# A change to a kernel

A Trainium2 kernel in raw Bass. Each change is traced through the code before it is run; then its result is given, and at the end why.

## The inputs

From the reference program:

~~~python
D_MODEL = 1024
BATCH = 1
SEQ = 256
DEPTH = 2
HEAD_DIM = 64
CHUNK = 64
FOX_HEADS = 4
FOX_BLOCK = 128
GLA_HEADS = 4
GLA_LOWRANK = 16
GLA_TAU = 16.0
RET_HEADS = 4
ROPE_THETA = 10000.0
SSD_HEADS = 8
SSD_GROUPS = 2
SSD_STATE = 64
SSD_CONV = 4
SSD_INNER = SSD_HEADS * HEAD_DIM
SSD_CONV_CH = SSD_INNER + 2 * SSD_GROUPS * SSD_STATE
FOX_W = FOX_HEADS * HEAD_DIM
GLA_W = GLA_HEADS * HEAD_DIM
RET_W = RET_HEADS * HEAD_DIM
N_BRANCH = 4
FFN_HIDDEN = ((8 * D_MODEL + 3 * 256 - 1) // (3 * 256)) * 256
NORM_EPS = 1e-6
IN_SPLITS = (FOX_W, FOX_W, FOX_W, FOX_HEADS,
             GLA_W, GLA_W, GLA_W, GLA_LOWRANK, GLA_W,
             RET_W, RET_W, RET_W, RET_W,
             SSD_INNER, SSD_CONV_CH, SSD_HEADS,
             N_BRANCH * D_MODEL)
N_IN = sum(IN_SPLITS)
N_BRANCHES = 4
BRANCH_WIDTH = D_MODEL // N_BRANCHES
MOBA_HEADS = 4
MOBA_HEAD_DIM = BRANCH_WIDTH // MOBA_HEADS
MOBA_BLOCK = 256
MOBA_TOPK = 3
Q_BLOCK = 128
CONV_WIDTH = 3
DIFF_HEADS = 4
def setup_inputs(seed=0):
    out = dict(first_inputs(seed))
    for name, value in second_inputs(seed + 1).items():
        if name != "x":
            out[name + "_2"] = value
    return out
def setup_inputs(seed=0):
    import zlib
    import numpy as np
    out = dict(_drawn_inputs(seed))
    spreads = {}
    factors = {'fox_qn': 3.825,
     'fox_kn': 5.695,
     'gla_norm': 2.858,
     'ret_norm': 2.851,
     'ssd_conv_b': 3.059,
     'diff_lambda_2': 2.89,
     'ssd_norm': 2.985,
     'diff_subln_g_2': 3.668,
     'pool_scale_2': 2.999,
     'ffn_norm_g_2': 2.861}
    for name, (base, spread) in spreads.items():
        noise = np.random.default_rng([zlib.crc32(name.encode()), seed]).standard_normal(out[name].shape)
        drawn = base * np.exp(spread * noise) if base else spread * noise
        out[name] = jnp.asarray(drawn.astype(out[name].dtype))
    for name, factor in factors.items():
        out[name] = (out[name] * factor).astype(out[name].dtype)
    return out
~~~

## The kernel

This version passes the check below. Parts that the changes do not touch are left out, as marked.

~~~python
import math
from contextlib import ExitStack
import numpy as np
import concourse.bass as bass
from concourse import mybir
F32 = mybir.dt.float32
F32R = mybir.dt.float32r
I32 = mybir.dt.int32
U32 = mybir.dt.uint32
ALU = mybir.AluOpType
ACT = mybir.ActivationFunctionType
AX = mybir.AxisListType.X
P = 128
D = 1024
S = 256
KT = D // P
NT = S // P
# ... lines 18 to 22 left out
NE = 8
MORE = (2 * S) // (P + 1)
JOBS = NE + MORE + 1
FB = 256
# ... lines 27 to 55 left out
    at = 0
# ... lines 57 to 61 left out
    return np.eye(P, dtype=np.float32)
# ... lines 63 to 78 left out
def parameter_block(v):
# ... lines 80 to 88 left out
    half = lambda m: np.concatenate([twice(m), none(1)], 2)
# ... lines 90 to 99 left out
    at, out = 0, []
# ... lines 101 to 123 left out
def block_chunks(wa, wb, wd):
    J = wa.shape[1] // FB
    both = np.concatenate([wa.reshape(D, J, FB), wb.reshape(D, J, FB)], 2).reshape(D, J * 2 * FB)
# ... lines 127 to 177 left out
def program(nc, a, out, stop=99):
    ctx = ExitStack()
    with ctx:
# ... lines 181 to 186 left out
        def sb(name, shape, dtype=F32, at=None):
            size = int(np.prod(shape[1:])) * 4
            if at is None:
                at = top[0]
                top[0] += size + (-size) % 32
                assert top[0] <= base + room, (name, top[0] - base, room)
            return nc.alloc_sbuf_tensor_at(name, shape, dtype, offset=at)
        ring_at = top[0]
# ... lines 195 to 202 stand in the diff
        g_at = top[0]
        gates = sb("gates", [P, NT, 4096])
# ... lines 205 to 211 left out
        rstd_row = sb("rstd_row", [P, S], at=u_at + 9216)
# ... lines 213 to 220 stand in the diff
        rope_t = sb("rope_t", [P, 3, NT, 8, 32], at=g_at + 8192)
        sq = sb("sq", [P, NT, 512], at=g_at + 16384)
        fgain = sb("fgain", [P, D], at=g_at + 16384)
        NC = max(v[0] + v[1] for v in CST.values())
        cst = sb("cst", [P, NC])
        def C(name, lo_=0, n=None):
            at, w = CST[name]
            return cst[:, at + lo_:at + (w if n is None else lo_ + n)]
# ... lines 229 to 239 left out
        nstat = sb("nstat", [P, 8])
# ... lines 241 to 250 left out
        E = sb("E", [P, 6, 256])
# ... lines 252 to 311 left out
        jobpos, jobgate = jobtab[:, 0:NT], jobtab[:, NT:2 * NT]
# ... lines 313 to 328 left out
        hnorm = sb("hnorm", [P, NT, D], at=g_at + 20480)
# ... lines 330 to 333 left out
        bank = [ctx.enter_context(nc.psum_tensor(f"bank{i}", [P, 512], F32)) for i in range(8)]
        X = [4, 5, 6, 7]
# ... lines 336 to 339 left out
        def sem(name):
            return ctx.enter_context(nc.semaphore(name))
        full = [sem(f"bank_full{i}") for i in range(8)]
        free = [sem(f"bank_free{i}") for i in range(8)]
# ... lines 344 to 352 left out
        par2_loaded, rows_out, bias_in, fgain_in, stored = (sem(n) for n in
            ("par2_loaded", "bias_rows_out", "bias_in", "final_gain_in", "stored"))
        narrow_loaded, tiles_set = sem("narrow_loaded"), sem("constant_tiles_set")
        tri_ready = sem("triangles_ready")
        strips_zeroed = sem("strips_zeroed")
        angles_ready, rot_ready, rates_ready = sem("angles_ready"), sem("rotary_ready"), sem("rates_ready")
        lam_summed, lam_exp = sem("lambda_sums"), sem("lambda_exp")
        first_in = [sem(f"first_weights_in{i}") for i in range(3)]
        first_hi, first_lo = sem("first_weights_hi"), sem("first_weights_lo")
        norm_rstd, norm_h, norm_hi = sem("norm_rstd"), sem("norm_rows"), sem("norm_hi")
        silu_done, ghi_done = sem("silu_done"), sem("gated_hi")
        first_block_done, side_ready, gate_scaled, product_ready, glo_done = (sem(n) for n in
            ("first_channels_done", "remainder_products_out", "gate_scaled", "gated_product_ready", "gated_lo"))
        diag_ready = sem("rstd_diagonal_ready")
        route_m, route_e = sem("route_max"), sem("route_exp")
        chosen_ready, routed = sem("chosen_ready"), sem("routed")
        router_rounded, router_split = sem("router_rounded"), sem("router_split")
        rows_gained = sem("rows_gained")
        pick_ready = sem("pick_ready")
        gather_hi = sem("gather_hi")
        normal_out, slots_zeroed, places_ready, slots_filled = (sem(n) for n in
# ... lines 374 to 379 stand in the diff
        dve_link, act_link, pool_link = sem("vector_link"), sem("scalar_link"), sem("pool_link")
        STEPS = dict(z_abs=1, z_log=1, decay=1, fox_ss=1, fox_rstd=1, fox_qn=1, z_hi=1, z_lo=1, rows_hi=1, kq_hi=8, cb_lo=1, fox_exp=4, fox_p=4,
                     gla_prod=1, gla_p=4, gate_tanh=2, br_ss=3, br_rstd=3, y_gla=1, y_ret=1, rope=1, ret_decay=4,
                     conv_out=3, conv_tanh=3, xbc=3, ssd_x=1, ssd_e=8, ssd_p=8, ssd_dx=2, z_tanh=1, y_ssd=1,
                     y_hi=5, merged=8, whole=4, m_hi=4,
                     moba_exp=4, moba_p=4, conv_in=1, dif_exp=8, dif_p=4, kq2_hi=4, y_split=1, d_ss=1, d_rstd=1, y_dif=1, y_conv=1,
                     y_hi_b=4, merged_b=8, whole_b=4, m_hi_b=4)
        T = {name: sem(name) for name in STEPS}
        def at(name, l, n=1):
# ... lines 389 to 407 left out
        def claim(key, *banks, streamed=False):
            for b in banks:
                uses[b] += 1
                USE[key, b] = uses[b]
                if not streamed:
                    fulls[b] += 1
                    FULL[key, b] = fulls[b]
# ... lines 415 to 424 left out
        for k in phases:
# ... lines 426 to 460 left out
            else:
                J = FFJ[k[0]]
                FFB[k] = ffb
                if k[0] == "moe":
# ... lines 465 to 469 left out
                    for j in range(J):
                        claim((k, "U", j), j % 2, streamed=True)
                        if j == J - 1:
                            claim((k, "next"), 2, 3)
                        claim((k, "T", j), j % 2)
                    claim((k, "D"), X[0], X[1], streamed=True)
                    JU, JF = [m - n for m, n in zip(uses, u0)], [m - n for m, n in zip(fulls, f0)]
                    HALF[k, "last"] = len(HALF) + 1
# ... lines 478 to 484 stand in the diff
                        claim((k, "U", j), 0, 1, 2, 3, streamed=True)
                    claim((k, "R"), X[3])
                    claim((k, "D"), *X, streamed=True)
                    HALF[k, "D"] = len(HALF) + 1
                    c += 3 * J
                    ffb += 2 * J
                    last_x = [(b, USE[(k, "D"), b] + 1) for b in X]
        END = c
        READY = dict(zip(phases, XREADY))
# ... lines 494 to 498 left out
        def use(key, b):
            return USE[key, b]
        def ev(key, b):
            return USE[key, b] + 1
        def fl(key, b):
            return FULL[key, b]
        def ybank(k, i):
            return X[i % 4] if k[0] == "mix1" else X[2] if i in (0, 2) else X[3]
        def yrow(k, kt, part):
            if k[0] == "mix2" and kt > 1:
                return yrows[kt // 2 - 1][part][:, kt % 2, :]
# ... lines 510 to 515 stand in the diff
            u0(0, 0, 0)
            u1(0, 0, 1)
# ... lines 518 to 543 left out
        def job_walk(eng, J, first, last, u0, tr, u1, dn, behind, late, after=lambda j: None):
# ... lines 545 to 571 left out
        def each_job(eng, job):
            job(0, True, False)
            eng.wait_ge(routed, 1)
            nj = eng.value_load(jobs_i[0:1, MORE + 1:MORE + 2], min_val=NE, max_val=NE + MORE)
            end = eng.value_load(jobs_i[0:1, MORE + 2:MORE + 3], min_val=NE - 1, max_val=NE + MORE - 1)
            with eng.Fori(1, end) as e:
                job(e, False, False)
            job(end, False, True)
            return nj
        block = ctx.enter_context(nc.Block())
        @block.sync
        def _(sp):
# ... lines 584 to 595 left out
            for c in range(END - 2):
                if c == 2:
                    sp.dma_start(cst[:, :], a["cst"]).then_inc(cst_loaded, 16)
# ... lines 599 to 605 left out
            def job(e, expert, before):
# ... lines 607 to 610 left out
            sp.wait_ge(routed, 1)
            nj = sp.value_load(jobs_i[0:1, MORE + 1:MORE + 2], min_val=NE, max_val=NE + MORE)
            with sp.Fori(1, NE) as e:
                job(e, e, e - 1)
            with sp.If(nj > NE):
                with sp.Fori(NE, nj) as e:
                    before, expert = (sp.value_load(jobs_i[0:1, bass.ds(e - NE + i, 1)], min_val=0, max_val=NE - 1) for i in range(2))
                    job(e, expert, before)
# ... lines 619 to 627 stand in the diff
            ident = ident_t[:, :]
            def tr(dst, src):
# ... lines 630 to 687 left out
            def norm(k, tiles):
# ... lines 689 to 699 left out
            def rest_of_norm(k):
                key = ("norm", k[1], k[0])
                pe.wait_ge(free[X[1]], ev(key, X[1]))
                if READY[key] is not None:
                    norm(key, (2, 3))
# ... lines 705 to 958 left out
            def mixer(k):
# ... lines 960 to 1016 left out
                for pos in range(2 * nb):
                    n, half = divmod(pos, 2)
# ... lines 1019 to 1062 left out
            def feed_forward(k, J):
                c0 = CH[k]
                def up(j, it, c, half):
                    if j == 0:
                        for i in (2, 3) if half else (0,):
                            pe.wait_ge(free[X[i]], ev(("norm", k[1], k[0]), X[i]))
                    s, h = (c0 + c) % RAW, (c0 + c) % HI
# ... lines 1070 to 1097 stand in the diff
                        pe.wait_ge(free[b], use((k, "R"), b))
                        pe.wait_ge(diag_ready, DENSE[k] + 1)
                        for t in range(NT):
                            last = mm(bank[b][:, t * P:t * P + P], C("ones"), diag[:, t, :], start=True, stop=True)
                        last.then_inc(full[b], 1)
                def down(j, it, c):
                    if j == 0:
                        for b in X:
                            pe.wait_ge(free[b], use((k, "D"), b))
                    pe.wait_ge(glo_done, FFB[k] + 2 * j + 2 + 4 * it)
                    gh, gl = gated(j)
# ... lines 1109 to 1114 stand in the diff
                for i in range(2):
                    b = 2 + i
                    pe.wait_ge(free[b], use((k, "gather"), b))
                    for m in range(4):
                        for t in range(NT):
                            last = mm(bank[b][:, m * P:m * P + P], hrow[:, t, (4 * i + m) * P:(4 * i + m + 1) * P],
                                      pick[:, t, :], start=t == 0, stop=t == NT - 1)
                    last.then_inc(full[b], 1)
            def scatter(k, J, nj):
                last = nj - 1
                def turned():
                    b = X[2]
                    pe.wait_ge(pick_ready, 2)
                    pe.wait_ge(free[b], use((k, "turned"), b))
# ... lines 1129 to 1140 stand in the diff
                s, h = c % RAW, c % HI
                pe.wait_ge(lo_ready, c + 1 + 6 * it + 3 * J * e)
                def part(m, n):
                    dst, first, final = bank[X[n]][:, :], j == 0 and m == 0, j == J - 1 and m == 1
                    w = slice(m * 1024 + n * 512, m * 1024 + n * 512 + 512)
                    mm(dst, ghi[:, m, j % 2, :], hi[:, h, w], start=first, stop=False)
                    mm(dst, glo[:, m, j % 2, :], hi[:, h, w], start=False, stop=False)
                    return mm(dst, ghi[:, m, j % 2, :], lo[:, s, w], start=False, stop=final)
# ... lines 1149 to 1154 stand in the diff
                        between()
                last.then_inc(w_used, 1)
            def expert_job(k, J, e, first, last):
                c0, per = CH[k] - 1, 3 * J
                def up(j, it, c, half):
                    b = j % 2
                    if half == 0:
                        pe.wait_ge(free[b], use((k, "U", j), b) + 2 * it + JU[b] * e)
                    if j == 0:
                        pe.wait_ge(free[2 + half], ev((k, "gather"), 2 + half) + JU[2 + half] * e)
# ... lines 1165 to 1190 left out
                def down(j, it, c):
# ... lines 1192 to 1194 left out
                    down_rows(k, J, j, it, c, e, None if j == J - 1 else e,
                              between=(lambda: turn_block(J - 1, 0)) if last and j == J - 2 else lambda: None)
# ... lines 1197 to 1199 left out
            for k, ready in zip(phases, XREADY):
# ... lines 1201 to 1207 left out
                else:
                    b = X[0]
                    pe.wait_ge(router_split, 1)
                    for kt in range(KT):
                        if kt % 2 == 0:
                            pe.wait_ge(free[X[kt // 2]], ev(("norm", k[1], "moe"), X[kt // 2]))
                        o = bank[b][0:NE, 0:S]
                        mm(o, router_hi[:, kt, :], xhi[:, kt, :], start=kt == 0, stop=False)
# ... lines 1216 to 1226 stand in the diff
                    for o, m in ((8, "triu"), (16, "ones")):
# ... lines 1228 to 1233 stand in the diff
        @block.scalar
        def _(act):
            links = [0]
            def link(ins):
                links[0] += 1
                ins.then_inc(act_link, 1)
                act.wait_ge(act_link, links[0])
            def go(dst, src, f, **kw):
                return nc.scalar.activation(dst, src, f, **kw)
            def conv(c, it=0, eo=0, per=0):
                if c >= END and not per:
                    return
                act.wait_ge(raw_full[c % RAW], 16 * (c // RAW + 1) + 16 * it + 16 * (per // RAW) * eo)
                if c >= HI:
                    act.wait_ge(w_used, c - HI + 1 + 6 * it + per * eo)
                go(hi[:, c % HI, :], raw[:, c % RAW, :], ACT.Copy).then_inc(hi_ready, 1)
            def conv_first(i):
                act.wait_ge(first_in[i] if i < 3 else raw_full[0], 16)
                w = slice(512 * i, 512 * i + 512)
                go(hi[:, 0, w], raw[:, 0, w], ACT.Copy).then_inc(first_hi if i < 3 else hi_ready, 1)
# ... lines 1254 to 1260 left out
            def norm(k, n, ready):
                def squares():
# ... lines 1263 to 1266 left out
                    for t in range(NT):
                        last[:] = [go(hnorm[:, t, :] if k[2] == "moe" else hrow[:, t, :], x[:, t, :], ACT.Square,
                                  accum_out=nstat[:, t:t + 1])]
                last = []
                def scale():
# ... lines 1272 to 1288 left out
                between = n > 0 and k[2] != "moe"
# ... lines 1290 to 1316 left out
            def softmax_exp(key, b, h, dst, done):
                act.wait_ge(free[b], ev(key, b))
                go(dst[:, 0:P], dst[:, 0:P], ACT.Exp, scale=-1.0, bias=small[:, 16 + 2 * h:17 + 2 * h], accum_out=small[:, 32 + h:33 + h])
                go(dst[:, P:3 * P], dst[:, P:3 * P], ACT.Exp, scale=-1.0, bias=small[:, 17 + 2 * h:18 + 2 * h],
                   accum_out=small[:, 36 + h:37 + h]).then_inc(done, 1)
            def evac(key, b, dst, src, f=ACT.Copy, **kw):
                go(dst, src, f, **kw).then_inc(free[b], 1)
            def gemm_out(k, n):
# ... lines 1325 to 1327 left out
                for t in range(NT):
# ... lines 1329 to 1331 left out
                    else:
                        o = (n - mixb) * 512
                        evac((k, "gemm", n), b, gates[:, t, o:o + 512], bank[b][:, :], ACT.Tanh,
                             scale=nstat[:, 6 + t:7 + t])
# ... lines 1336 to 1490 left out
            def round_merged(k, half):
                for i in (2 * half, 2 * half + 1):
                    b = mbank(k, i)
                    wait_full((k, "mT", i), b)
                    go(mhi[:, 2 * i:2 * i + 2, :], bank[b][:, :].rearrange("p (j t) -> p j t", j=2), ACT.Copy,
                       scale=0.5).then_inc(T["m_hi" if k[0] == "mix1" else "m_hi_b"], 1)
            def mixer(k):
# ... lines 1498 to 1517 left out
                if first:
                    for i in range(1, ny):
                        round_y(k, i)
                    for j in range(4 * ny):
                        if j % 4 == 0:
                            conv(c + j // 4 + 2)
# ... lines 1524 to 1526 left out
                for i in range(4):
                    conv(c + i + 2)
                    if i == 1:
                        round_merged(k, 1)
# ... lines 1531 to 1537 stand in the diff
                        else:
                            act.wait_ge(w_used, c0 + c + 1 + 6 * it)
# ... lines 1540 to 1545 stand in the diff
                    if j == J - 1:
                        rounded(j, it)
                def rounded(j, it):
                    for m in range(2):
                        act.wait_ge(product_ready, FFB[k] + 2 * j + m + 1 + 4 * it)
                        go(gated(j)[0][:, m, :, :].rearrange("p t n -> p (t n)"), gprod[:, m, :], ACT.Copy).then_inc(ghi_done, 1)
# ... lines 1552 to 1555 left out
            def gathered(k, e):
                for i in range(2):
                    b = 2 + i
                    act.wait_ge(full[b], fl((k, "gather"), b) + JF[b] * e)
                    go(xhi[:, 4 * i:4 * i + 4, 0:P], bank[b][:, :].rearrange("p (m n) -> p m n", m=4), ACT.Copy).then_inc(gather_hi, 1)
            def rows_done(k, J, o, e, by_half=False, halves=(0, 1)):
                for n in halves:
                    if by_half and n == 0:
# ... lines 1564 to 1570 stand in the diff
                    if not (last and j == J - 2):
                        conv(c0 + c + 2, it, e, per)
                def up_done(j, it, c):
                    conv(c0 + c + 2, it, e, per)
# ... lines 1575 to 1578 left out
                def turn(j, it):
                    b = j % 2
                    act.wait_ge(full[b], fl((k, "T", j), b) + it + JF[b] * e)
                    go(ghi[:, :, j % 2, :], bank[b][:, 0:FB].rearrange("p (a b) -> p a b", a=2), ACT.Copy).then_inc(ghi_done, 1)
# ... lines 1583 to 1593 left out
            eps1, eps2 = epst[:, 0:1], epst[:, 1:2]
# ... lines 1595 to 1599 left out
            for k, ready in zip(phases, XREADY):
# ... lines 1601 to 1607 left out
                else:
                    def normalised(t):
                        act.wait_ge(rows_gained, t + 1)
                        go(hnorm[:, t, :], hrow[:, t, :], ACT.Copy, scale=nstat[:, 4 + t:5 + t]).then_inc(rows_normal, 1)
# ... lines 1612 to 1614 left out
                    normalised(1)
                    gathered(k, 0)
# ... lines 1617 to 1627 stand in the diff
        def _(dve):
            links = [0]
            V = nc.vector
            def link(ins):
                links[0] += 1
                ins.then_inc(dve_link, 1)
                dve.wait_ge(dve_link, links[0])
            def conv(c, it=0, eo=0, per=0):
                if c >= END and not per:
                    return
                dve.wait_ge(hi_ready, c + 1 + 6 * it + per * eo)
                V.tensor_tensor(lo[:, c % RAW, :], raw[:, c % RAW, :], hi[:, c % HI, :].bitcast(F32),
                                ALU.subtract).then_inc(lo_ready, 1)
            def conv_first(i):
# ... lines 1642 to 1646 left out
                V.tensor_tensor(lo[:, 0, w], raw[:, 0, w], hi[:, 0, w].bitcast(F32), ALU.subtract).then_inc(first_lo if i < 3 else lo_ready, 1)
            def lo_tiles(b, hi_sem, hi_val, i, gain, row=lambda kt, part: (xhi, xlo)[part][:, kt, :]):
# ... lines 1649 to 1656 left out
            def add_to_x(k, n):
# ... lines 1658 to 1665 left out
                for t in range(NT):
                    b, xx = banks[2 * n + t], x[:, t, n * 512:n * 512 + 512]
                    V.tensor_tensor(xx, bank[b][:, :], xx, ALU.add).then_inc(free[b], 1)
            def norm(k, n, before=None):
# ... lines 1670 to 1672 left out
                if f is None:
                    moe = phases[-1][0] == "moe"
                    if not moe:
                        dve.wait_ge(norm_rstd, n + 1)
                    dve.wait_ge(fgain_in, 16)
# ... lines 1678 to 1684 stand in the diff
                if f == "moe":
                    dve.wait_ge(router_rounded, 1)
                    V.tensor_tensor(router_lo[:, :, :], router[:, :, :], router_hi[:, :, :].bitcast(F32), ALU.subtract).then_inc(router_split, 1)
                col = (lambda kt: cols1[:, l, kt:kt + 1]) if f == "mix1" else (lambda kt: cols1[:, l, 8 + kt:9 + kt]) if f == "ffn1" \
                    else (lambda kt: cols2[:, l, kt:kt + 1]) if f == "mix2" else (lambda kt: cols2[:, l, 8 + kt:9 + kt])
                if f == "moe":
                    conv(CH[f, l] + 1)
# ... lines 1692 to 1695 left out
                if n > 0 and f == "mix1":
                    dve.wait_ge(narrow_rounded, l + 1)
                    V.tensor_tensor(wsm_lo[:, l], wsm[:, l], wsm_hi[:, :, :].bitcast(F32), ALU.subtract).then_inc(narrow_split, 1)
# ... lines 1699 to 1725 left out
            def maxima(key, b, h, dst, near, far):
                wait_full(key, b)
                V.tensor_tensor_reduce(out=dst[:, 0:P], in0=bank[b][:, 0:P], in1=near, scale=-1.0, scalar=BIG, op0=ALU.add, op1=ALU.min,
                                       accum_out=small[:, 16 + 2 * h:17 + 2 * h])
                V.tensor_tensor_reduce(out=dst[:, P:3 * P], in0=bank[b][:, P:3 * P], in1=far, scale=-1.0, scalar=BIG, op0=ALU.add, op1=ALU.min,
                                       accum_out=small[:, 17 + 2 * h:18 + 2 * h]).then_inc(free[b], 1)
# ... lines 1732 to 1773 left out
            def convolved(k, i):
                l = k[1]
                dve.wait_ge(T["conv_tanh"], at("conv_tanh", l, i + 1))
                xx = E[:, 2 * i:2 * i + 2, :]
# ... lines 1778 to 2106 left out
            def feed_forward(k, J):
# ... lines 2108 to 2111 left out
                def up_done(j, it, c):
# ... lines 2113 to 2118 left out
                    def scaled(m):
                        for i, dst in ((2 * m + 1, gprod), (2 * m, silu)):
# ... lines 2121 to 2132 stand in the diff
                        dve.wait_ge(free[b], ev((k, "R"), b))
                        scaled(0)
                    scaled(1)
                    if j == J - 1:
                        products(j, it)
                def products(j, it):
# ... lines 2139 to 2141 left out
                    for m in range(2):
                        dve.wait_ge(ghi_done, f0 + 2 * j + m + 1 + 4 * it)
                        gh, gl = (part[:, m, :, :].rearrange("p t n -> p (t n)") for part in gated(j))
                        V.tensor_tensor(gl, gprod[:, m, :], gh.bitcast(F32), ALU.subtract).then_inc(glo_done, 1)
# ... lines 2146 to 2148 left out
                def up_begun(j, it, c):
                    conv(c0 + c + 2, it)
                    if j == 0:
                        dve.wait_ge(norm_rstd, NORMS["norm", k[1], k[0]] + 1)
                        for t in range(NT):
                            last = V.tensor_scalar(diag[:, t, :], ident_t[:, :], nstat[:, 4 + t:5 + t], None, ALU.mult)
                        last.then_inc(diag_ready, 1)
                walk(dve, J, up_begun, turn, up_done, down)
            def pick_first():
                for t in range(NT):
                    last = V.tensor_scalar(pick[:, t, :], C("slots"), jobpos[:, t, 0:1], nstat[:, 4 + t:5 + t], ALU.is_equal, ALU.mult)
                last.then_inc(pick_ready, 1)
# ... lines 2161 to 2168 stand in the diff
            def gathered(k, e, halves=(0, 1)):
                for i in halves:
                    b, rows = 2 + i, slice(4 * i, 4 * i + 4)
                    dve.wait_ge(gather_hi, 2 * e + i + 1)
                    V.tensor_tensor(xlo[:, rows, 0:P], bank[b][:, :].rearrange("p (m n) -> p m n", m=4),
# ... lines 2174 to 2183 stand in the diff
                    dve.wait_ge(rows_back, 16 * 2 * NT)
                dve.wait_ge(x_summed, p)
# ... lines 2186 to 2337 left out
                    last = V.tensor_scalar(lam[:, l, 3:4], C("ones", 0, 1), LAM_INIT[l], None, ALU.mult)
# ... lines 2339 to 2355 left out
            for k in phases:
# ... lines 2357 to 2363 left out
                else:
                    route(k)
                    nj = each_job(dve, lambda e, first, last: expert_job(k, FFJ["moe"], e, first, last))
# ... lines 2367 to 2374 left out
        def _(pool):
            G = nc.gpsimd
            links = [0]
            def link(ins):
                links[0] += 1
                ins.then_inc(pool_link, 1)
                pool.wait_ge(pool_link, links[0])
# ... lines 2382 to 2438 left out
            def expert_jobs(k):
# ... lines 2440 to 2450 left out
                def fetch_rows(e):
                    pool.dma_start(slot_i[:, :], slot_rows[bass.ds(e * P, P), 0:1]).then_inc(slot_in, 16)
                    pool.wait_ge(slot_in, 16 * e)
                    G.tensor_tensor(pulse[:, 1:2], pulse[:, 0:1], pulse[:, 0:1], ALU.add).then_inc(pulsed, 1)
                    pool.indirect_dma_start(xg[:, :], None, normal_rows, bass.IndirectOffsetOnAxis(slot_i[:, 0:1], 0)).then_inc(xg_in, 16)
                def job(e, first, last):
                    if not first:
                        for n in range(2):
                            pool.wait_ge(free[X[n]], ev((k, "D"), X[n]) + JU[X[n]] * (e - 1))
                        pool.dma_start(expert_rows[bass.ds((e - 1) * P, P), :], y[:, :]).then_inc(y_out, 16)
                        pool.wait_ge(y_out, 16 * e)
                        pool.wait_ge(pulsed, e)
                    if last:
                        G.tensor_tensor(pulse[:, 1:2], pulse[:, 0:1], pulse[:, 0:1], ALU.add).then_inc(pulsed, 1)
                    else:
                        if not first:
# ... lines 2467 to 2477 stand in the diff
                        pool.wait_ge(free[b], v)
                    pool.dma_start(biasT[:, :, :], bass.AP(scratch.tensor, 1, [[1, P], [384, 8], [1, S]])).then_inc(bias_in, 16)
# ... lines 2480 to 2483 left out
                elif k[0] == "norm" and k[2] == "moe":
# ... lines 2485 to 2487 left out
                    for t in range(NT):
                        G.tensor_tensor(hrow[:, t, :], x[:, t, :], mgain[:, :], ALU.mult).then_inc(rows_gained, 1)
# ... lines 2490 to 2509 left out
FFJ = {"ffn1": FH1 // FB, "ffn2": FH1 // FB, "moe": FH2 // FB}
# ... lines 2511 to 2530 left out
    arrays.update(cst=constants(), ident=identity(), onehot=bias_buckets(), poolw=pool_matrices(), ones8=np.ones((1, 8), np.float32))
# ... lines 2532 to 2543 left out
~~~

## The check

Each version is built for the chip and then run in the instruction-level simulator with its race detector on. The run must end, and the outputs must be finite and agree with the reference within bounds. A version can fail by a data race, a semaphore race, a deadlock, NaN or inf, wrong values, a read of memory that it has not written, or a refusal by the build. The simulator fills memory that was never written with NaN and refuses most reads of bytes that still belong to an earlier tile.

## Change 1, to the kernel above

~~~diff
--- before.py
+++ after.py
@@ -195,8 +195,8 @@
         raw = sb("raw", [P, RAW, 2048])
         lo = sb("w_lo", [P, RAW, 2048], F32R, at=ring_at)
         hi = sb("w_hi", [P, HI, 2048], F32R)
-        xboth = sb("xboth", [P, 2, 10, S], F32R)
-        xhi, xlo = xboth[:, 0, :, :], xboth[:, 1, :, :]
+        xboth = sb("xboth", [P, 10, 2, S], F32R)
+        xhi, xlo = xboth[:, :, 0, :], xboth[:, :, 1, :]
         x = sb("x", [P, NT, D])
         u_at = top[0]
         u = sb("u", [P, NT, 4096])
@@ -213,8 +213,13 @@
         side = sb("side", [P, 4, S], at=u_at + 10240)
         pick = sb("pick", [P, NT, P], at=u_at + 8192)
         pick_g = sb("pick_g", [P, NT, P], at=u_at + 9216)
-        pick_t = sb("pick_t", [P, NT, P], at=u_at + 10240)
+        pick_t = sb("pick_t", [P, NT, P], F32R, at=u_at + 10240)
         y = sb("y", [P, D], at=u_at + 11264)
+        y_hi = sb("y_hi", [P, D], F32R, at=u_at + 11264)
+        y_lo = sb("y_lo", [P, D], F32R, at=u_at + 28672)
+        last_gate = sb("last_gate", [P, NT], at=u_at + 26400)
+        squares4 = sb("squares4", [P, 2, NT], at=u_at + 26432)
+        inverse2 = sb("inverse2", [P, 2 * NT], at=u_at + 26464)
         mhi = sb("mhi", [P, KT, S], F32R, at=u_at + 4096)
         mlo = sb("mlo", [P, KT, S], F32R, at=u_at + 16384 + 4096)
         hrow = sb("hrow", [P, NT, D], at=g_at)
@@ -374,6 +379,8 @@
             ("normal_rows_out", "slots_zeroed", "places_ready", "slots_filled"))
         pulsed = sem("pool_pulsed")
         rows_normal, root_ready = sem("rows_normal"), sem("final_root_ready")
+        y_rounded, squared, base_ready, gained, inverse_ready, scaled = (sem(n) for n in
+            ("last_rows_rounded", "final_squares", "final_base_ready", "final_columns_gained", "final_inverse_ready", "final_columns_scaled"))
         slot_in, xg_in, y_out, rows_back, x_summed = (sem(n) for n in
             ("slot_in", "gathered_rows_in", "expert_rows_out", "expert_rows_back", "x_summed"))
         moe_gain_in = sem("moe_gain_in")
@@ -478,7 +485,7 @@
                     claim((k, "turned"), X[2])
                     for b in (2, 3):
                         uses[b], fulls[b] = uses[b] - 1, fulls[b] - 1
-                    claim((k, "scatter"), X[2], X[3], 2, 3)
+                    claim((k, "scatter"), X[3], 2, 3, X[2])
                     c += 2
                 else:
                     for j in range(J):
@@ -510,6 +517,7 @@
             return (xhi, xlo)[part][:, 8 + kt if kt < 2 else kt - 2, :]
         def branch_sem(k, j):
             return (w_used, CH[k] + 32 + j // 4 + 1) if j % 4 == 3 else (up_done, UPS[k, j])
+        SCATTER = ((X[3], 0, 0), (2, 1, 0), (3, 0, 1), (X[2], 1, 1))
         def strips(a):
             return zs[:, a].rearrange("p t (j s) -> p t s j", s=32)
         def walk(eng, J, u0, tr, u1, dn, middle=None, late=lambda: None):
@@ -619,9 +627,13 @@
             before = sp.value_load(jobs_i[0:1, bass.ds(nj - NE, 1)], min_val=0, max_val=NE - 1)
             fetch(c0 - 1, chunk(before, per - 1), nj, per)
             for t in range(NT):
-                sp.wait_ge(norm_h, t + 1)
-                sp.dma_start(out[t * P:t * P + P, :], hrow[:, t, :]).then_inc(stored, 16)
-            sp.wait_ge(stored, 16 * NT)
+                for n in (1, 0):
+                    if n == 1:
+                        sp.wait_ge(norm_h, t + 1)
+                    else:
+                        sp.wait_ge(scaled, t + 1)
+                    sp.dma_start(out[t * P:t * P + P, n * 512:n * 512 + 512], hrow[:, t, n * 512:n * 512 + 512]).then_inc(stored, 16)
+            sp.wait_ge(stored, 16 * 2 * NT)
         @block.tensor
         def _(pe):
             mm = nc.tensor.matmul
@@ -1070,28 +1082,22 @@
                     pe.wait_ge(lo_ready, c0 + c + 1 + 6 * it)
                     def channels(m, kk):
                         kt, w = 4 * half + kk, slice(kk * 512 + (m % 2) * FB + m // 2 * P, kk * 512 + (m % 2) * FB + m // 2 * P + P)
-                        both = bank[m][:, :].rearrange("p (a b) -> p a b", a=2)
                         if kt < KT - 1:
-                            mm(both, hi[:, h, w], xboth[:, :, kt, :], start=kt == 0, stop=False)
+                            mm(bank[m][:, :], hi[:, h, w], xboth[:, kt, :, :].rearrange("p a n -> p (a n)"), start=kt == 0, stop=False)
                             return mm(bank[m][:, 0:S], lo[:, s, w], xhi[:, kt, :], start=False, stop=False)
                         mm(bank[m][:, 0:S], lo[:, s, w], xhi[:, kt, :], start=False, stop=False)
-                        return mm(both, hi[:, h, w], xboth[:, :, kt, :], start=False, stop=True)
-                    if j == 0 and half == 0:
-                        for m in range(4):
-                            pe.wait_ge(free[m], use((k, "U", j), m))
+                        return mm(bank[m][:, :], hi[:, h, w], xboth[:, kt, :, :].rearrange("p a n -> p (a n)"), start=False, stop=True)
+                    for m in range(4):
+                        if half == 0:
+                            if j == 0 and m == 2:
+                                rest_of_norm(k)
+                            pe.wait_ge(free[m], use((k, "U", j), m) + 2 * it)
                         for kk in range(4):
-                            if kk == 2:
-                                rest_of_norm(k)
-                            for m in range(4):
-                                last = channels(m, kk)
-                    else:
-                        for m in range(4):
-                            if half == 0:
-                                pe.wait_ge(free[m], use((k, "U", j), m) + 2 * it)
-                            for kk in range(4):
-                                last = channels(m, kk)
-                            if half == 1 and m == 1:
-                                last.then_inc(first_block_done, 1)
+                            if (j, half, m, kk) == (0, 0, 0, 2):
+                                pe.wait_ge(free[X[1]], ev(("norm", k[1], k[0]), X[1]))
+                            last = channels(m, kk)
+                        if half == 1 and m == 1:
+                            last.then_inc(first_block_done, 1)
                     last.then_inc(w_used, 1)
                     if j == 0 and half == 1:
                         b = X[3]
@@ -1109,6 +1115,9 @@
                     gemm_rows(X, c0 + c, lambda kk, t: (gh[:, kk, t, :], gl[:, kk, t, :]), j == 0, j == J - 1, it, by_half=j == J - 1,
                               middle=(lambda: next_norm(k)) if j == J - 1 else lambda: None)
                 walk(pe, J, lambda j, it, c: up(j, it, c, 0), lambda j, it: None, lambda j, it, c: up(j, it, c, 1), down)
+            def finite_products(widths):
+                for n in widths:
+                    mm(bank[X[3]][:, 0:n], C("ones"), cst[:, 0:n], start=True, stop=True)
             def gather(k):
                 pe.wait_ge(rows_gained, NT)
                 pe.wait_ge(pick_ready, 1)
@@ -1129,12 +1138,18 @@
                     for t in range(NT):
                         done = tr(bank[b][:, t * P:t * P + P], pick_g[:, t, :])
                     done.then_inc(full[b], 1)
-                down_rows(k, J, J - 1, 0, 0, nj, between=turned, by_half=True)
-                for b, (t, n) in zip((X[2], X[3], 2, 3), ((0, 0), (0, 1), (1, 0), (1, 1))):
-                    pe.wait_ge(free[b], use((k, "scatter"), b) + JU[b] * last)
+                def spread(n):
                     pe.wait_ge(free[X[n]], ev((k, "D"), X[n]) + JU[X[n]] * last)
-                    mm(bank[b][:, :], pick_t[:, t, :], y[:, n * 512:n * 512 + 512], start=True, stop=True).then_inc(full[b], 1)
-            def down_rows(k, J, j, it, o, e, job=None, between=lambda: None, by_half=False):
+                    if n == 0:
+                        pe.wait_ge(free[X[2]], ev((k, "turned"), X[2]))
+                    for b, t, half in SCATTER:
+                        if half == n:
+                            pe.wait_ge(free[b], use((k, "scatter"), b) + JU[b] * last)
+                            mm(bank[b][:, :], pick_t[:, t, :], y_hi[:, n * 512:n * 512 + 512], start=True, stop=False)
+                            mm(bank[b][:, :], pick_t[:, t, :], y_lo[:, n * 512:n * 512 + 512], start=False, stop=True).then_inc(full[b], 1)
+                down_rows(k, J, J - 1, 0, 0, nj, between=turned, by_half=True, late=lambda: spread(0))
+                spread(1)
+            def down_rows(k, J, j, it, o, e, job=None, between=lambda: None, by_half=False, late=lambda: None):
                 job = e - 1 if job is None else job
                 pe.wait_ge(free[j % 2], ev((k, "T", j), j % 2) + 2 * it + JU[j % 2] * job)
                 c = CH[k] - 1 + o
@@ -1149,6 +1164,8 @@
                 for i in range(2):
                     for r in range(2):
                         last = part(r, i) if by_half else part(i, r)
+                        if (i, r) == (1, 0):
+                            late()
                     if i == 0:
                         if by_half:
                             last.then_inc(half_done, 1)
@@ -1216,11 +1233,13 @@
                         mm(o, router_hi[:, kt, :], xlo[:, kt, :], start=False, stop=False)
                         last = mm(o, router_lo[:, kt, :], xhi[:, kt, :], start=False, stop=kt == KT - 1)
                     last.then_inc(full[b], 1)
+                    finite_products((256,))
                     pe.wait_ge(free[b], use((k, "router"), b))
                     for t in range(NT):
                         last = nc.tensor.transpose(bank[b][:, t * NE:t * NE + NE], lgT[0:NE, t * P:t * P + P], ident_t[0:NE, 0:NE])
                     last.then_inc(full[b], 1)
                     b = X[1]
+                    finite_products((512, 512))
                     pe.wait_ge(free[b], use((k, "rank"), b))
                     pe.wait_ge(chosen_ready, 1)
                     mm(bank[b][:, 0:8], C("triu"), chosen[:, 0, :], start=True, stop=True)
@@ -1228,6 +1247,7 @@
                         mm(bank[b][:, o:o + 8], C("ones"), chosen[:, 0, :], start=True, stop=False)
                         last = mm(bank[b][:, o:o + 8], C(m), chosen[:, 1, :], start=False, stop=True)
                     last.then_inc(full[b], 1)
+                    finite_products((512, 256))
                     gather(k)
                     nj = each_job(pe, lambda e, first, last: expert_job(k, FFJ["moe"], e, first, last))
                     scatter(k, FFJ["moe"], nj)
@@ -1531,7 +1551,8 @@
             def feed_forward(k, J):
                 c0 = CH[k]
                 def up_done(j, it, c):
-                    conv(c0 + c + 2, it)
+                    if j > 0:
+                        conv(c0 + c + 2, it)
                     for m in range(2):
                         if m == 0:
                             act.wait_ge(first_block_done, FFB[k] // 2 + j + 1 + 2 * it)
@@ -1540,6 +1561,8 @@
                         for i in (2 * m, 2 * m + 1):
                             last = go(side[:, i, :], bank[i][:, S:2 * S], ACT.Copy)
                         last.then_inc(side_ready, 1)
+                        if (j, m) == (0, 0):
+                            conv(c0 + c + 2, it)
                     for m in range(2):
                         act.wait_ge(gate_scaled, FFB[k] + 2 * j + m + 1 + 4 * it)
                         go(silu[:, m, :], silu[:, m, :], ACT.Silu).then_inc(silu_done, 1)
@@ -1564,7 +1587,10 @@
                         act.wait_ge(half_done, HALF[k, "last"])
                     else:
                         act.wait_ge(w_used, CH[k] - 1 + o + 1 + 3 * J * e)
-                    go(y[:, n * 512:n * 512 + 512], bank[X[n]][:, :], ACT.Copy).then_inc(free[X[n]], 1)
+                    if by_half:
+                        go(y_hi[:, n * 512:n * 512 + 512], bank[X[n]][:, :], ACT.Copy).then_inc(y_rounded, 1)
+                    else:
+                        go(y[:, n * 512:n * 512 + 512], bank[X[n]][:, :], ACT.Copy).then_inc(free[X[n]], 1)
             def expert_job(k, J, e, first, last):
                 c0, per = CH[k] - 1, 3 * J
                 def down(j, it, c):
@@ -1617,11 +1643,21 @@
                     nj = each_job(act, lambda e, first, last: expert_job(k, FFJ["moe"], e, first, last))
                     rows_done(k, FFJ["moe"], 0, nj, True)
                     link(go(nstat[:, 6:7], nstat[:, 4:5], ACT.Sqrt))
+                    for b, t, n in SCATTER:
+                        act.wait_ge(free[b], ev((k, "scatter"), b) + JU[b] * (nj - 1))
+                        half = slice(n * 512, n * 512 + 512)
+                        last = go(hnorm[:, t, half], x[:, t, half], ACT.Square, accum_out=squares4[:, n, t:t + 1])
+                        if n == 0:
+                            last.then_inc(squared, 1)
+                        else:
+                            link(last)
+                            act.wait_ge(base_ready, 1)
+                            go(inverse2[:, t:t + 1], squares4[:, 1, t:t + 1], ACT.Sqrt, scale=1.0 / D,
+                               bias=inverse2[:, 2 + t:3 + t]).then_inc(root_ready, 1)
                     for t in range(NT):
-                        for b in ((X[2], X[3]), (2, 3))[t]:
-                            act.wait_ge(free[b], ev((k, "scatter"), b) + JU[b] * (nj - 1))
-                        link(go(hrow[:, t, :], x[:, t, :], ACT.Square, accum_out=nstat[:, t:t + 1]))
-                        go(nstat[:, 4 + t:5 + t], nstat[:, t:t + 1], ACT.Sqrt, scale=1.0 / D, bias=eps1).then_inc(root_ready, 1)
+                        act.wait_ge(gained, t + 1)
+                        act.wait_ge(inverse_ready, t + 1)
+                        go(hrow[:, t, 0:512], hrow[:, t, 0:512], ACT.Copy, scale=inverse2[:, t:t + 1]).then_inc(scaled, 1)
             if phases[-1][0] != "moe":
                 norm(("norm", 0, None), n, last_x)
         @block.vector
@@ -1678,7 +1714,11 @@
                     for t in range(NT):
                         if moe:
                             dve.wait_ge(root_ready, t + 1)
-                            link(V.reciprocal(nstat[:, 4 + t:5 + t], nstat[:, 4 + t:5 + t]))
+                            V.reciprocal(inverse2[:, t:t + 1], inverse2[:, t:t + 1]).then_inc(inverse_ready, 1)
+                            dve.wait_ge(inverse_ready, t + 1)
+                            V.scalar_tensor_tensor(out=hrow[:, t, 512:D], in0=x[:, t, 512:D], scalar=inverse2[:, t:t + 1], in1=fgain[:, 512:D],
+                                                   op0=ALU.mult, op1=ALU.mult).then_inc(norm_h, 1)
+                            continue
                         V.scalar_tensor_tensor(out=hrow[:, t, :], in0=x[:, t, :], scalar=nstat[:, 4 + t:5 + t], in1=fgain[:, :],
                                                op0=ALU.mult, op1=ALU.mult).then_inc(norm_h, 1)
                     return
@@ -2121,12 +2161,14 @@
                             dve.wait_ge(free[i], ev((k, "U", j), i) + 2 * it)
                             last = V.tensor_tensor(dst[:, m, :], dst[:, m, :], rstd_row[:, :], ALU.mult)
                         last.then_inc(gate_scaled, 1)
-                    conv(c0 + c + 2, it)
+                    if j > 0:
+                        conv(c0 + c + 2, it)
                     added(0)
                     if j > 0:
                         scaled(0)
                     added(1)
                     if j == 0:
+                        conv(c0 + c + 2, it)
                         b = X[3]
                         wait_full((k, "R"), b)
                         V.tensor_copy(rstd_row[:, :], bank[b][:, 0:S]).then_inc(free[b], 1)
@@ -2161,8 +2203,8 @@
             def pick_last(k, e):
                 b = X[2]
                 for t in range(NT):
-                    last = V.tensor_scalar(pick_g[:, t, :], C("slots"), jobpos[:, t, bass.ds(e, 1)], jobgate[:, t, bass.ds(e, 1)],
-                                           ALU.is_equal, ALU.mult)
+                    V.tensor_copy(last_gate[:, t:t + 1], jobgate[:, t, bass.ds(e, 1)])
+                    last = V.tensor_scalar(pick_g[:, t, :], C("slots"), jobpos[:, t, bass.ds(e, 1)], None, ALU.is_equal)
                 last.then_inc(pick_ready, 1)
                 wait_full((k, "turned"), b)
                 V.tensor_copy(pick_t[:, :, :].rearrange("p t n -> p (t n)"), bank[b][:, 0:NT * P]).then_inc(free[b], 1)
@@ -2174,10 +2216,18 @@
                                     xhi[:, rows, 0:P].bitcast(F32), ALU.subtract).then_inc(free[b], 1)
             def scattered(k, e):
                 dve.wait_ge(x_summed, 4 * NT)
-                for b, (t, n) in zip((X[2], X[3], 2, 3), ((0, 0), (0, 1), (1, 0), (1, 1))):
-                    xx = x[:, t, n * 512:n * 512 + 512]
-                    dve.wait_ge(full[b], fl((k, "scatter"), b) + JF[b] * e)
-                    V.tensor_tensor(xx, bank[b][:, :], xx, ALU.add).then_inc(free[b], 1)
+                for n in range(2):
+                    half = slice(n * 512, n * 512 + 512)
+                    dve.wait_ge(y_rounded, n + 1)
+                    V.tensor_tensor(y_lo[:, half], bank[X[n]][:, :], y_hi[:, half].bitcast(F32), ALU.subtract).then_inc(free[X[n]], 1)
+                    if n == 1:
+                        dve.wait_ge(squared, NT)
+                        V.tensor_scalar(inverse2[:, 2:4], squares4[:, 0, :], 1.0 / D, 1e-6, ALU.mult, ALU.add).then_inc(base_ready, 1)
+                    for b, t, m in SCATTER:
+                        if m == n:
+                            dve.wait_ge(full[b], fl((k, "scatter"), b) + JF[b] * e)
+                            V.scalar_tensor_tensor(out=x[:, t, half], in0=bank[b][:, :], scalar=last_gate[:, t:t + 1], in1=x[:, t, half],
+                                                   op0=ALU.mult, op1=ALU.add).then_inc(free[b], 1)
             def returned(p):
                 t, i, n = p // 4, p // 2 % 2, slice(p % 2 * 512, p % 2 * 512 + 512)
                 if p == 0:
@@ -2467,11 +2517,15 @@
                             for b in (2, 3):
                                 pool.wait_ge(full[b], fl((k, "next"), b) + JF[b] * (e - 1))
                         fetch_rows(e + 1)
-                each_job(pool, job)
+                nj = each_job(pool, job)
                 for t in range(NT):
                     for i in range(2):
                         pool.indirect_dma_start(back[i][:, t, :], None, expert_rows,
                                                 bass.IndirectOffsetOnAxis(back_i[:, t, i:i + 1], 0)).then_inc(rows_back, 16)
+                pool.wait_ge(fgain_in, 16)
+                for b, t, n in SCATTER[0:NT]:
+                    pool.wait_ge(free[b], ev((k, "scatter"), b) + JU[b] * (nj - 1))
+                    G.tensor_tensor(hrow[:, t, 0:512], x[:, t, 0:512], fgain[:, 0:512], ALU.mult).then_inc(gained, 1)
             for k, ready in zip(phases, XREADY):
                 if k[0] == "norm" and k[2] == "mix2" and k[1] == 0:
                     for b, v in ready:
~~~

### Trace

1. Hunks in order.
 - `xboth` becomes `[P, 10, 2, S]`; `xhi`, `xlo` become strided views.
 - `pick_t` becomes F32R. New tiles: `y_hi` (over `y`), `y_lo` (u_at+28672), `last_gate`, `squares4`, `inverse2` (u_at+26400..26480).
 - Six new semaphores.
 - The scatter claim is reordered; the `SCATTER` table is added.
 - SP stores by half rows, on `norm_h` and `scaled`.
 - PE dense `up`: bank-by-bank order for j=0, contiguous moving operand.
 - PE `finite_products` into bank X[3]; `spread` runs through `late` inside `down_rows`.
 - ACT: `conv` is moved for j=0; the last rows go to `y_hi`; the final norm is split by half.
 - DVE: final norm, moved `conv`, `last_gate`, `scattered`.
 - Pool: gain multiply into `hrow[:, t, 0:512]`.

2. `xboth`. Bytes stay 2*10*256*4 = 20480. `xboth[:, kt, :, :]` has 2 by 256 contiguous elements, so `"p a n -> p (a n)"` gives 512 columns: hi in 0:256, lo in 256:512. That is what the old `both` view received, and ACT still copies `bank[i][:, S:2 * S]` to `side`. Printed slices such as `xhi[:, 4 * i:4 * i + 4, 0:P]` remain valid views with a longer row step. A use of `xboth` in left-out lines cannot be checked; the printed uses close.

3. Dense `up`, j=0, half 0. Is a tile read before it is evacuated? Bank X[0] covers kt 0,1, and `free[X[0]]` is waited on at entry. At (m=0, kk=2) PE waits `free[X[1]]`, which covers kt 2,3. `rest_of_norm` now runs at m=2 and issues norm tiles 2,3. Half 1 waits X[2] and X[3] before kt 4..7. Each bank m waits `free[m]` before its `start=kt == 0`. The old branch had no `2 * it` for j=0, so it=0 there and the value is unchanged. `first_block_done` was already raised only in half 1 at m=1. Could the waits at m=0 need tiles that `rest_of_norm` issues later? X[1] belongs to the earlier tiles, since its wait stands inside `rest_of_norm` before `norm(key, (2, 3))`. No cycle.

4. Moved `conv`, j=0 with c=1. ACT: wait `first_block_done`, copy `side` of banks 0,1, `conv(c0+3)`, then the m=1 wait for `w_used` c0+2. The `w_used` wait in `conv` is c0+4-HI. PE's half 1 needs only chunk c0+1, already converted, so it reaches `w_used` c0+2 without this `conv`. Values up to that hold for HI of at least 2. DVE does `added(0)`, `added(1)`, `conv`, then `wait_full((k, "R"), b)`. ACT raises both `side_ready` counts without DVE's later work. `hi_ready` and `lo_ready` keep their chunk order. No cycle.

5. `finite_products`. Is X[3] free? The router loop waits `free[X[kt // 2]]` at kt=6, which is X[3]'s norm evacuation, before the first call. No printed reader touches X[3] until scatter, whose first matmul there has `start=True`. Both are PE writes, and the Trainium skill states matmuls complete in program order. The 512-column fp32 output fits one bank. The width and magnitudes of `cst` are in left-out lines; the result is never consumed.

6. Bank counts at scatter. The claim reorder changes no per-bank count: one each for X[3], 2, 3, X[2], with X[2] after "turned". `finite_products` raises nothing. The last free of X[0], X[1] moves from ACT to DVE, still one each. Could ACT's earlier increments race DVE's? PE reaches the last D only after waiting the earlier free, so they are ordered.

7. Last job, deadlock check. PE by_half order: part(0,0), part(1,0), `half_done`, `turned`, part(0,1), `late` = `spread(0)`, part(1,1), `w_used`, `spread(1)`.
 - `spread(0)` waits `free[X[0]]`: DVE's `y_lo` half 0, after `y_rounded` 1, after ACT's `half_done` wait.
 - DVE first needs `x_summed` 8, hence `rows_back` 64. Pool's last `job(end)` waits D of job end-1 only, and ACT frees that row outside the by_half path. Pool's new waits come after it issues the `back` DMAs. So `late` does not depend on its own completion.
 - DVE half 1 waits `y_rounded` 2, which needs `w_used`. PE reaches that with no further DVE work. DVE frees X[1] before waiting `squared`, so `spread(1)` is not blocked.
 - ACT's `squared` needs the half 0 frees, which DVE already issued. Then `base_ready` follows. No cycle.

8. Values and operands of scatter. `pick_g` is now 0/1, transposed and written to F32R `pick_t`. `y_hi` is ACT's F32R rounding, `y_lo` the DVE remainder, so both matmul operands are F32R, start then stop in one bank. The gate comes back as `last_gate[:, t:t + 1]`, indexed by token partition, matching `bank` rows and `x[:, t]`. Is `last_gate` stale for a same-engine read, against which the Trainium skill warns? Between lie the `pick_g` instruction whose `pick_ready` PE awaits, `full` for "turned", and `y_rounded`; DVE waits on those. This chain of waits closes it. The scalar operand is `[P, 1]` SBUF with one PSUM tensor, which is legal.

9. Bank accesses. DVE reads X[0] only after `y_rounded` from ACT; PE then writes X[1], X[3] and 2. `y_lo` half 1 reads X[1] after ACT's read, itself after `w_used`. No two engines share a bank at once.

10. Final norm. Squares of half 0 go to `squares4[:, 0, t]`, both written before DVE reads at `squared` 2. DVE writes `inverse2[:, 2:4]` = sum/D + 1e-6. ACT does sqrt(sum1/D + that) into `inverse2[:, t]`, after `link(last)` covers its own accumulator and after `base_ready`. DVE inverts after `root_ready`, with `inverse_ready` waited on by itself. While DVE inverts column 0, ACT reads column 3 and writes column 1: disjoint words.

11. Output halves. Pool multiplies x half 0 by `fgain` after X[3]'s, then bank 2's scatter free: `SCATTER[0:2]` has t=0, t=1, both n=0. Operands are SBUF, legal for Pool. ACT waits `gained` and `inverse_ready`, scales in place and raises `scaled`. DVE writes columns 512:1024 and raises `norm_h`. SP waits the matching semaphore before each store; four stores give 64 = 16*2*NT. ACT's junk goes to `hnorm` (g_at+20480 on), clear of `hrow` (to g_at+8192) and `fgain` (to g_at+20480).

12. Does Pool's `fgain_in` wait deadlock? The issuer of that load is left out; if Pool issued it after `expert_jobs` it would, but nothing printed says so.

13. New addresses. `y_lo` ends at 28672+4096 = 32768, the size of `u`. `mlo` ends at 28672. The small tiles lie in `mlo`'s range, a mixer buffer dead by then. Buffers on left-out lines could overlap; undecidable from what is printed. `y_hi` over `y`: Pool waits on `y_out` for the earlier row store before it issues the `back` DMAs, DVE waits on their `rows_back`, and the address is the one the old last rows used.

14. Forecast: no printed line yields a fault. The riskiest access is `spread(0)` reading `y_hi`/`y_lo` in mid `down_rows`, closed by `.then_inc(free[X[n]], 1)` on DVE's `y_lo` write. Residual risk is hidden overlap of the new u-region tiles and the origin of `fgain_in`. The version is expected to pass.

Verdict before the run: it passes the check (chance of passing: 82 in 100).

### Result

The version passed the check. It also gave the right result on a Trainium2 chip.

## Why change 1 passed

A near version failed with a data race:

~~~text
RaceCondition: Single-core race (core 0)
READ(xboth_52) without proper synchronization with prior op WRITE(xboth_52) which is Activation instruction #179, but this READ is only synchronized with Activation instructions through #178.
Prior Instruction I-10935 : ACT Activation wait:S[bank_full5]>=16 out=[dt.float32r@xboth_52_set+1024:[[5120, 128], [1, 256]]] in=[dt.float32@bank5_set:[[512, 128], [1, 256]], 0, dt.float32@par_82_set+10:[[512, 128], [1, 1]], 0] func=ActivationFunctionType.Copy 
[cut]
~~~

From that version to this one:

~~~diff
--- before.py
+++ after.py
@@ -1094,4 +1094,6 @@
                             pe.wait_ge(free[m], use((k, "U", j), m) + 2 * it)
                         for kk in range(4):
+                            if (j, half, m, kk) == (0, 0, 0, 2):
+                                pe.wait_ge(free[X[1]], ev(("norm", k[1], k[0]), X[1]))
                             last = channels(m, kk)
                         if half == 1 and m == 1:
~~~

The easiest break is the dense `up` at `j == 0`, where normalised tiles are still arriving. Each pair of tiles comes from one bank: `free[X[0]]` covers kt 0 and 1, `free[X[1]]` kt 2 and 3.

The old order called `rest_of_norm(k)` at `kk == 2` for all four banks, and its wait on `free[X[1]]` came before every read of kt 2. The new order finishes bank 0 over kt 0 to 3 and calls `rest_of_norm` only at `m == 2`. The line that keeps this right is `pe.wait_ge(free[X[1]], ev(("norm", k[1], k[0]), X[1]))` at `(0, 0, 0, 2)`.

The near version lacks that wait. The message names the ACT write `xboth_52_set+1024` of 256 elements after `bank_full5`. In the layout `[P, 10, 2, S]` a kt step is 512 elements, so 1024 is the hi part of kt 2, and bank 5 is `X[1]`. The cut message does not print the reader. It is likely bank 0's matmul at kt 2, synchronised only through Activation instruction #178.

The rule comes from the code and the message: an engine must wait for another engine's write before reading it. The later kt 4 to 7 keep their waits on `X[2]` and `X[3]` in half 1.

The trace in hindsight. The forecast was right. Step 3 decided it: it quoted the wait at `(m=0, kk=2)`, tied X[1] to kt 2,3 and saw that `rest_of_norm` moves to m=2. Step 14 named `spread(0)` as the riskiest access; the near run shows nothing about that one.

Steps 2, 5, 12 and 13 rested on left-out lines: other uses of `xboth`, the contents of `cst`, the issuer of the `fgain` load, and unseen buffers over the new tiles. For the tested inputs the simulator pass and the right chip result show no failure from them; the lines themselves remain unprinted.

To carry over. When a matmul loop is turned from tile-by-tile to bank-by-bank order, find the first read of each tile in the new order and check that the wait for its evacuation still precedes it, even where that wait sat inside a helper that was moved later.
